# A change to a kernel

A Trainium2 kernel in raw Bass. Each change is traced through the code before it is run; then its result is given, and at the end why.

## The inputs

From the reference program:

~~~python
D_MODEL = 2048
BATCH = 1
SEQ = 256
DEPTH = 2
DEC_BATCH = 8
DEC_SEQ = 8
PAST_LEN = 2048
PAGE_SIZE = 128
N_EVEN = (DEPTH + 1) // 2
N_ODD = DEPTH // 2
EPS = 1e-6
CONV_W = 4
W_LRU = D_MODEL // 2
LRU_BLOCKS = 16
LRU_BS = W_LRU // LRU_BLOCKS
LRU_C = 8.0
H_GLA = 4
DK_GLA = D_MODEL // (4 * H_GLA)
DV_GLA = D_MODEL // (2 * H_GLA)
GLA_RANK = 16
GLA_TAU = 16.0
GLA_CHUNK = 64
_HK = H_GLA * DK_GLA
_HV = H_GLA * DV_GLA
SPLIT0 = (W_LRU, 2 * W_LRU, 2 * W_LRU + _HK, 2 * W_LRU + 2 * _HK, 2 * W_LRU + 2 * _HK + _HV, 2 * W_LRU + 2 * _HK + 2 * _HV)
IN0_COLS = 2 * W_LRU + 2 * _HK + 2 * _HV + GLA_RANK
MIX0 = W_LRU + _HV
M_PROJ = 2
D_INNER = M_PROJ * D_MODEL
H_M = 4
DH_M = D_INNER // H_M
QKV_BS = 4
M_CHUNK = 64
N_GROUPS = 4
E_PER_GROUP = 4
N_EXPERTS = N_GROUPS * E_PER_GROUP
TOP_K_FINE = 2
D_EXPERT = 256
kernel_name = 'hawk_gla_mlstm_hmoe_step'
~~~

The reference program's inputs, by name, type and shape:

~~~text
x_prompt: float32 [1, 256, 2048]
x_sample: float32 [8, 8, 2048]
state_lru_conv: float32 [1, 8, 3, 1024]
state_lru_h: float32 [1, 8, 1024]
state_gla_S: float32 [1, 8, 4, 128, 256]
state_mlstm_conv: float32 [1, 8, 3, 4096]
state_mlstm_C: float32 [1, 8, 4, 1024, 1024]
state_mlstm_n: float32 [1, 8, 4, 1024]
state_mlstm_m: float32 [1, 8, 4]
norm_mix_g: float32 [2, 2048]
norm_ffn_g: float32 [2, 2048]
norm_final_g: float32 [2048]
l0_w_in: float32 [1, 2048, 5136]
l0_lru_conv_w: float32 [1, 4, 1024]
l0_lru_conv_b: float32 [1, 1024]
l0_lru_wa: float32 [1, 16, 64, 64]
l0_lru_ba: float32 [1, 1024]
l0_lru_wx: float32 [1, 16, 64, 64]
l0_lru_bx: float32 [1, 1024]
l0_lru_lam: float32 [1, 1024]
l0_gla_wa2: float32 [1, 16, 512]
l0_gla_ba2: float32 [1, 512]
l0_gla_norm_g: float32 [1, 1024]
l0_w_out: float32 [1, 2048, 2048]
l1_w_up: float32 [1, 2048, 8192]
l1_conv_w: float32 [1, 4, 4096]
l1_conv_b: float32 [1, 4096]
l1_wq: float32 [1, 1024, 4, 4]
l1_wk: float32 [1, 1024, 4, 4]
l1_wv: float32 [1, 1024, 4, 4]
l1_w_ig: float32 [1, 12288, 4]
l1_b_ig: float32 [1, 4]
l1_w_fg: float32 [1, 12288, 4]
l1_b_fg: float32 [1, 4]
l1_skip: float32 [1, 4096]
l1_norm_g: float32 [1, 4096]
l1_w_down: float32 [1, 4096, 2048]
moe_w_rg: float32 [2, 2048, 4]
moe_b_rg: float32 [2, 4]
moe_w_re: float32 [2, 2048, 16]
moe_b_re: float32 [2, 16]
moe_w_gate: float32 [2, 16, 2048, 256]
moe_w_up: float32 [2, 16, 2048, 256]
moe_w_down: float32 [2, 16, 256, 2048]
~~~

## The kernel

This version passes the check below. Parts that the changes do not touch are left out, as marked.

~~~python
from contextlib import ExitStack, contextmanager
import concourse.bass as bass
from concourse import mybir
ALU = mybir.AluOpType
ACT = mybir.ActivationFunctionType
AX_X = mybir.AxisListType.X
F32 = mybir.dt.float32
BF16 = mybir.dt.bfloat16
I32 = mybir.dt.int32
P = 128
D = 2048
T_P = 256
B = 8
T_S = 8
T = T_P + B * T_S
TILES = [(0, 128), (128, 128), (256, 64)]
EPS = 1e-6
CW = 4
DC = D // P
W_LRU = 1024
LC = W_LRU // P
# ... lines 22 to 29 left out
IC = DI // P
DH = DI // H
HC = DH // P
NE, NG, EG = 16, 4, 4
FE = 256
CONV0 = (IN0C + 1) * T
GC = 32
# ... lines 37 to 39 left out
KPS = 4
TPB = 4
SPL = 3
ROWS72 = SPL * SPL * T_S
CAP = 64
OVER = 10
# ... lines 46 to 49 left out
PARAM_TILES = [
# ... lines 51 to 65 left out
    def __init__(self, nc, count=150):
# ... lines 67 to 75 left out
                def _(pool):
                    pool.sem_clear(range(min(numbers), max(numbers) + 1))
# ... lines 78 to 82 left out
def signal(m, name):
    yield m.signals.take()
    m.signals.held -= 1
class Mem:
    def __init__(self, nc, ctx):
        self.signals = Signals(nc)
        def sb(name, shape, dt=F32):
            return ctx.enter_context(nc.sbuf_tensor(name, shape, dt))
        self.x = sb("x_resid", [P, DC, T])
        self.xn = sb("x_norm", [P, DC * T])
        self.ring = sb("ring", [P, NSLOT * SLOT])
        self.arena = sb("arena", [P, 21600])
        self.ident = sb("ident", [P, P])
        self.identb = sb("identb", [P, P], BF16)
        self.ones = sb("ones", [P, P])
        self.causal = sb("causal", [P, P])
        self.causal32 = sb("causal32", [P, P])
        self.causal8 = sb("causal8", [64, 64])
        self.prm = sb("params", [P, len(PARAM_TILES) * P])
        self.decay = sb("decay", [P, 2 * LC])
        self.keep32 = sb("keep32", [P, T])
        self.small = sb("small", [P, 1088])
        self.rows = sb("gate_rows", [4, 7 * T])
        self.spare = sb("spare", [P, 2560])
        self.route = sb("route", [P, 2 * NE + OVER + CAP + 2 * PAIRS + 1 + 3])
# ... lines 108 to 113 left out
        self.psum = ctx.enter_context(nc.psum_tensor("psum", [P, 8, 512], F32))
        self.XN = self.xn[:, :].rearrange("p (c t) -> p c t", t=T)
def view(buf, at, *shape):
    n = 1
    for s in shape:
        n *= s
    v = buf[:, at:at + n]
    if len(shape) == 1:
        return v
    names = "abcd"[:len(shape)]
# ... lines 124 to 212 stand in the diff
        self.sq = view(m.arena, 20480, 2, T)
        self.rstd = view(m.arena, 20480 + 2 * T, T)
        self.squared, self.summed, self.root, self.normed = (
            ctx.enter_context(signal(m, name)) for name in ("squared", "summed", "root", "normed"))
    def scalar(self, act):
        for c in range(DC):
            if c >= 2:
                act.wait_ge(self.summed, c - 1)
            act.activation(self.sq[:, c % 2, :], self.m.x[:, c, :], ACT.Square).then_inc(self.squared, 1)
        act.wait_ge(self.root, 1)
        act.activation(self.rstd, self.rstd, ACT.Sqrt).then_inc(self.root, 1)
    def tensor(self, pe):
        for c in range(DC):
            pe.wait_ge(self.squared, c + 1)
            pe.matmul(self.m.psum[:, 7, 0:T], self.m.ones[:, :], self.sq[:, c % 2, :], start=(c == 0),
                      stop=(c == DC - 1)).then_inc(self.summed, 1)
    def vector(self, dve):
        dve.wait_ge(self.summed, DC)
        dve.tensor_scalar(self.rstd, self.m.psum[:, 7, 0:T], 1.0 / D, EPS, ALU.mult, ALU.add).then_inc(self.root, 1)
        dve.wait_ge(self.root, 2)
        dve.reciprocal(self.rstd, self.rstd)
        dve.drain()
        for c in range(DC):
            dve.scalar_tensor_tensor(self.out[:, c, :], self.m.x[:, c, :], param(self.m, self.gain, self.at + c),
                                     self.rstd, ALU.mult, ALU.mult).then_inc(self.normed, 1)
def linear(nc, m, weights, kc, rhs, copy_to=None, conv=None, norm=None, stored=None):
# ... lines 239 to 245 left out
    with ExitStack() as ctx:
# ... lines 247 to 253 left out
        norm = Norm(m, ctx, *norm, m.XN) if norm else None
        block = ctx.enter_context(nc.Block())
# ... lines 256 to 317 left out
        def _(dve):
            if norm:
                norm.vector(dve)
            if copy_to is not None:
                def convolve_pass(i, groups):
                    for cb in range(groups):
                        dve.wait_ge(by_act[cb], i * TPB + 2 * TPB)
                        conv.convolve(dve, (i * cbs + cb) * TPB, TPB).then_inc(by_dve[cb], 1)
# ... lines 326 to 338 left out
                        x = m.x[:, bass.ds(n, 1), :].squeeze(1)
                        dve.tensor_tensor(x, x, ps, ALU.add).then_inc(by_dve[cb], 1)
class Conv:
    def __init__(self, m, xin, xout, chunks, w_name, b_name, passes, silu, leave=0):
# ... lines 343 to 380 stand in the diff
            for k in range(count):
                c = first + k
                x, y = (v[:, bass.ds(c, 1), :].squeeze(1) for v in (self.xin, self.xout))
                w = self.m.prm[:, bass.ds(c + (self.w + j * self.chunks), 1)]
                if d == 0:
                    dve.tensor_scalar(y[:, 0:T_P], x[:, 0:T_P], w, self.m.prm[:, bass.ds(c + self.b, 1)], ALU.mult,
# ... lines 387 to 390 left out
                last = dve.scalar_tensor_tensor(ys[:, :, d:T_S], xs[:, :, 0:T_S - d], w, ys[:, :, d:T_S], ALU.mult,
# ... lines 392 to 398 left out
        def _(dve):
            for i in range(1 + B):
                end = T_P + i * T_S
                dve.tensor_copy(cols[:, i * 3 * chunks:(i + 1) * 3 * chunks].rearrange("p (r c) -> p c r", r=3),
                                xin[:, :, end - 3:end])
# ... lines 404 to 406 left out
def moe(nc, m, I, layer):
    xn = m.XN
# ... lines 409 to 411 left out
    tmp = [view(m.small, 96 + 16 * i, 3, 4) for i in range(10)]
# ... lines 413 to 418 left out
    spare, upto, moved = (view(m.small, 592 + 16 * i, NE) for i in range(3))
# ... lines 420 to 437 left out
    x_tok = view(m.arena, 8192, 3, D)
# ... lines 439 to 442 left out
    x_in = [view(m.xn, 2048, D), view(m.arena, 16384, D)]
# ... lines 444 to 455 left out
    with ExitStack() as ctx:
# ... lines 457 to 460 left out
        before = {"x_landed": [layer * 16 * (PAIRS - PAIRS // 2), layer * 16 * (PAIRS // 2)],
                  "y_stored": layer * PAIRS * 16, "y_landed": layer * 32}
# ... lines 463 to 469 left out
        norm = Norm(m, ctx, "norm_ffn_g", layer * DC, xn)
        block = ctx.enter_context(nc.Block())
# ... lines 472 to 616 left out
        def _(pe):
# ... lines 618 to 658 left out
            for j, (t0, n) in enumerate(TILES):
                for g in range(4):
# ... lines 661 to 666 left out
                    for c in range(4):
                        at = (4 * g + c) * P
# ... lines 669 to 673 left out
        def _(act):
# ... lines 675 to 677 left out
            for i in range(12):
# ... lines 679 to 681 left out
                rows = x_tok[0:n, j, :].rearrange("t (c q k) -> t q k c", c=DC, q=DC)[:, 4 * g:4 * g + 4]
# ... lines 683 to 869 left out
def store_columns(nc, m, columns, n, dram_rows):
    stage = view(m.xn, 0, 8, P)
    tiles = [(i, min(P, n - i)) for i in range(0, n, P)]
    with signal(m, "turned") as turned, signal(m, "copied") as copied, signal(m, "stored") as stored, \
            nc.Block() as block:
        @block.tensor
        def _(pe):
            for i, (a, k) in enumerate(tiles):
                pe.transpose(m.psum[0:k, i, 0:P], columns[:, a:a + k], m.ident[:, :]).then_inc(turned, 1)
        @block.scalar
        def _(act):
            for i, (a, k) in enumerate(tiles):
                act.wait_ge(turned, i + 1)
                act.copy(stage[0:k, i, :], m.psum[0:k, i, 0:P]).then_inc(copied, 1)
        @block.sync
        def _(sp):
            stores = 0
            for i, (a, k) in enumerate(tiles):
                sp.wait_ge(copied, i + 1)
                for lo, hi, rows in dram_rows:
                    f, t = max(lo, a), min(hi, a + k)
                    if f < t:
                        sp.dma_start(rows[f - lo:t - lo, :], stage[f - a:t - a, i, :]).then_inc(stored, 16)
                        stores += 1
            sp.wait_ge(stored, 16 * stores)
def first_projection(nc, m, I, O):
# ... lines 896 to 902 stand in the diff
    wa = view(m.arena, 15700, LC, P)
    wx = view(m.arena, 16800, LC, P)
    wt = view(m.arena, 18200, DC, RANK)
    r, g, a = (view(m.ring, 2560 * i, LC, T) for i in range(3))
    b, h = view(m.spare, 0, LC, T), xc
    ga = proj[:, GA:GA + LC]
    c8 = m.decay[:, 0:LC]
    tl = m.decay[:, LC:2 * LC]
    lam = m.prm[:, PCOL["l0_lru_lam"]:PCOL["l0_lru_lam"] + LC]
    h0 = m.prm[:, PCOL["state_lru_h"]:PCOL["state_lru_h"] + B * LC].rearrange("p (b c) -> p c b", b=B)
# ... lines 913 to 917 left out
    ab = view(m.spare, 0, H, T)
# ... lines 919 to 921 left out
    row_tiles = [(cols, 0, P), (cols, P, 27 * LC - P), (hl, 0, 9 * LC)]
    p_conv, s_conv = (O[n].rearrange("a b r (c p) -> (a b r c) p", p=P) for n in ("p_lru_conv", "s_lru_conv"))
    p_h, s_h = (O[n].rearrange("a b (c p) -> (a b c) p", p=P) for n in ("p_lru_h", "s_lru_h"))
    def cut(v, w):
# ... lines 926 to 944 stand in the diff
        @block.sync
# ... lines 946 to 953 stand in the diff
            for w, name in ((wa, "l0_lru_wa"), (wx, "l0_lru_wx")):
                src = I[name].rearrange("a (c two) i o -> two i (a c) o", two=2)
                sp.dma_start(w[0:64, :, 0:64], src[0]).then_inc(gates_in, 16)
                sp.dma_start(w[64:128, :, 64:128], src[1]).then_inc(gates_in, 16)
# ... lines 958 to 965 left out
            for q in range(B):
                sp.dma_start(ss[:, q, :, :], I["state_gla_S"][0, q].rearrange("h d e -> d h e")).then_inc(states_in, 16)
            sp.wait_ge(rows_kept, 3)
            n = 3 * LC
            sp.dma_start(p_conv, stage[0:n, 0, :]).then_inc(rows_stored, 16)
            sp.dma_start(s_conv[0:P - n, :], stage[n:P, 0, :]).then_inc(rows_stored, 16)
            sp.dma_start(s_conv[P - n:, :], stage[0:27 * LC - P, 1, :]).then_inc(rows_stored, 16)
            sp.dma_start(p_h, stage[0:LC, 2, :]).then_inc(rows_stored, 16)
            sp.dma_start(s_h, stage[LC:9 * LC, 2, :]).then_inc(rows_stored, 16)
            sp.wait_ge(rows_stored, 5 * 16)
            sp.wait_ge(states_in, 16 * B)
        @block.tensor
        def _(pe):
            def group(i):
                for s in range(SLOTS):
# ... lines 981 to 987 stand in the diff
                            mm = pe.matmul(m.psum[:, t, 0:T], slots[:, s, k, t * P:(t + 1) * P], m.XN[:, KPS * s + k, :],
                                           start=(s == 0 and k == 0), stop=(s == SLOTS - 1 and k == KPS - 1))
                            if s == SLOTS - 1 and k == KPS - 1:
                                mm.then_inc(w_done, 1)
                    if s < SLOTS - 1:
                        mm.then_inc(used[s], 1)
# ... lines 994 to 1001 stand in the diff
                mm = pe.matmul(m.psum[0:RANK, 4, 0:T], wt[:, k, :], m.XN[:, k, :], start=(k == 0), stop=(k == DC - 1))
            mm.then_inc(tail_done, 1)
            group(2)
            pe.wait_ge(gates_in, 64)
# ... lines 1006 to 1020 left out
            pe.wait_ge(w2_in, 16)
# ... lines 1022 to 1024 left out
            mm.then_inc(z_done, 1)
            group(7)
            group(8)
            pe.wait_ge(cols_made, 2)
            pe.wait_ge(z_made, 1)
            for i, (src, at, k) in enumerate(row_tiles):
                mm = pe.transpose(m.psum[0:k, 4, i * P:(i + 1) * P], src[:, at:at + k], m.ident[:, :])
            mm.then_inc(rows_turned, 1)
            group(9)
        @block.scalar
        def _(act):
            def keep(i):
                for t in range(TPB):
                    act.wait_ge(w_done, TPB * i + t + 1)
                    act.copy(proj[:, TPB * i + t, :], m.psum[:, t, 0:T]).then_inc(w_kept, 1)
            def sigmoid(q, dst, chunks):
                for c in chunks:
# ... lines 1042 to 1052 stand in the diff
            act.copy(proj[0:RANK, AL, :], m.psum[0:RANK, 4, 0:T]).then_inc(tail_kept, 1)
            keep(2)
            sigmoid(0, r, range(0, 4))
            keep(3)
# ... lines 1057 to 1068 left out
            act.activation(b, b, ACT.Sqrt, scale=-1.0).then_inc(om, 1)
            act.activation(ga, ga, ACT.Gelu_apprx_tanh).then_inc(ge, 1)
            keep(6)
            keep(7)
            act.wait_ge(z_made, 1)
            act.activation(ab, ab, ACT.Exp, scale=-1.0)
            act.drain()
            act.activation(ab, ab, ACT.Ln, bias=1.0).then_inc(lnd, 1)
            act.wait_ge(dd, 1)
            act.activation(qe, t1, ACT.Exp)
            act.activation(ke, t1, ACT.Exp, scale=-1.0)
            act.activation(qi, bc, ACT.Exp).then_inc(ee, 1)
            act.wait_ge(dd, 2)
            act.activation(kh, t1, ACT.Exp)
            act.activation(ebl, ebl, ACT.Exp).then_inc(ee, 1)
            keep(8)
            act.wait_ge(rows_turned, 1)
            for i, (_, _, k) in enumerate(row_tiles):
                act.copy(stage[0:k, i, :], m.psum[0:k, 4, i * P:(i + 1) * P]).then_inc(rows_kept, 1)
# ... lines 1088 to 1096 stand in the diff
            dve.tensor_tensor(c8, c8, tl, ALU.add)
            dve.drain()
            dve.tensor_scalar(c8, c8, -8.0, None, ALU.mult)
            for i in range(2):
                dve.wait_ge(w_kept, TPB * (i + 1))
                conv.convolve(dve, TPB * i, TPB).then_inc(convolved, 1)
            xa = proj[:, XA:XA + LC]
            for i in range(1 + B):
                end = T_P + i * T_S
                dve.tensor_copy(cols[:, i * 3 * LC:(i + 1) * 3 * LC].rearrange("p (r c) -> p c r", r=3),
                                xa[:, :, end - 3:end])
            dve.drain().then_inc(cols_made, 1)
            dve.wait_ge(expd, 2 + 2 * LC)
            dve.drain().then_inc(sig, 1)
            dve.tensor_tensor(g, g, xc, ALU.mult)
            dve.wait_ge(pwr, LC)
# ... lines 1113 to 1115 left out
            dve.wait_ge(pwr, 2 * LC)
# ... lines 1117 to 1167 left out
def gla(nc, m, I, O, stored):
# ... lines 1169 to 1181 left out
    rstd = view(m.small, 592, 10)
    def state(h, c):
# ... lines 1184 to 1191 left out
    with ExitStack() as ctx:
        (v_turned, v_kept, k_turned, k_kept, scored, masked, blocks_made, queries_made, keys_made, upd, taken, o_done, squared, reduced, var,
         root, inverted, intra, scaled_act, scaled_dve, turned, gated) = (ctx.enter_context(signal(m, n)) for n in names)
        block = ctx.enter_context(nc.Block())
        @block.sync
        def _(sp):
            for b in range(B):
                sp.wait_ge(taken, 8 * b + 8)
                sp.dma_start(O["s_gla_S"][0, b].rearrange("h d e -> d h e"), ss[:, b, :, :]).then_inc(stored, 16)
            sp.dma_start(O["p_gla_S"][0, 0].rearrange("h d e -> d h e"), sp_).then_inc(stored, 16)
# ... lines 1202 to 1274 left out
        def _(act):
            gg = proj[:, GG:GG + 8]
            act.activation(gg, gg, ACT.Silu)
            for j, (t0, n) in enumerate(TILES):
                bank = (5, 0, 2)[j]
# ... lines 1280 to 1301 left out
        def _(dve):
# ... lines 1303 to 1308 left out
            for h in range(H):
                dve.wait_ge(scored, h + 1)
                for j, (t0, n) in enumerate(TILES):
                    mask = m.causal8 if j == 2 else m.causal32
                    last = dve.tensor_tensor(att[0:n, h, j, 0:n], m.psum[0:n, h, j * P:j * P + n], mask[0:n, 0:n], ALU.mult)
                last.then_inc(masked, 1)
            for b in range(B):
                t0 = T_P + T_S * b
                last = dve.tensor_copy(qm[:, :, b, T_S * (b % 4):T_S * (b % 4 + 1)], qi[:, :, t0:t0 + T_S])
# ... lines 1318 to 1363 left out
def final_norm(nc, m, O):
    y = view(m.arena, 0, DC, T)
    y_tok = view(m.arena, DC * T, 3, D)
    with ExitStack() as ctx:
        norm = Norm(m, ctx, "norm_final_g", 0, y)
        turned, copied, stored = (ctx.enter_context(signal(m, n)) for n in ("turned", "copied", "stored"))
        block = ctx.enter_context(nc.Block())
        @block.tensor
        def _(pe):
            norm.tensor(pe)
            q = 0
            for j, (t0, n) in enumerate(TILES):
                for g in range(4):
                    pe.wait_ge(norm.normed, 4 * g + 4)
                    if q >= 8:
                        pe.wait_ge(copied, q - 7)
                    for c in range(4):
                        mm = pe.transpose(m.psum[0:n, q % 8, c * P:(c + 1) * P], y[:, 4 * g + c, t0:t0 + n], m.ident[:, :])
                    mm.then_inc(turned, 1)
                    q += 1
        @block.scalar
        def _(act):
            norm.scalar(act)
            q = 0
            for j, (t0, n) in enumerate(TILES):
                for g in range(4):
                    act.wait_ge(turned, q + 1)
                    act.copy(y_tok[0:n, j, g * 512:(g + 1) * 512], m.psum[0:n, q % 8, :]).then_inc(copied, 1)
                    q += 1
        @block.vector
        def _(dve):
            norm.vector(dve)
        @block.sync
        def _(sp):
            outs = [O["y_prompt"][0, 0:P, :], O["y_prompt"][0, P:T_P, :], O["y_sample"].rearrange("b t d -> (b t) d")]
            for j, (t0, n) in enumerate(TILES):
                sp.wait_ge(copied, 4 * (j + 1))
                sp.dma_start(outs[j], y_tok[0:n, j, :]).then_inc(stored, 16)
            sp.wait_ge(stored, 48)
class HeadNorm:
# ... lines 1404 to 1409 left out
        self.summed, self.centred, self.sqd, self.root = summed, centred, sqd, root
# ... lines 1411 to 1413 left out
    def sum(self, pe):
        for c in range(HC):
            mm = pe.matmul(self.m.psum[:, 6, 0:T], self.m.ones[:, :], self.x[:, c, :], start=(c == 0),
                           stop=(c == HC - 1))
        mm.then_inc(self.summed, 1)
# ... lines 1419 to 1456 left out
def gates_and_z(nc, m, I, O, conv, xm, xc, wq, wk, wv, blk, bg, bgf, u_col, m0, wc_row, ml, wcol, n0):
    NW = 3 * IC
# ... lines 1459 to 1481 left out
    with ExitStack() as ctx:
# ... lines 1483 to 1493 left out
        block = ctx.enter_context(nc.Block())
        @block.sync
        def _(sp):
# ... lines 1497 to 1508 left out
            src = I["state_mlstm_n"].rearrange("a b h (c p) -> (a b h c) p", p=P)
# ... lines 1510 to 1549 left out
        def _(pe):
# ... lines 1551 to 1597 left out
            for i, (a, k) in enumerate(row_tiles):
                bank = 7 if i < 4 else 4
# ... lines 1600 to 1617 left out
        def _(act):
# ... lines 1619 to 1648 left out
            for i, (a, k) in enumerate(row_tiles):
                bank = 7 if i < 4 else 4
# ... lines 1651 to 1662 left out
        def _(dve):
# ... lines 1664 to 1677 left out
            for o in range(QB):
                dve.wait_ge(spread, o + 1)
                dst = total if o == 0 else term
                for i, w in enumerate((wq, wk, wv)):
                    for e in range(2):
                        rows = m.psum[:, 4 + 2 * (o % 2) + e, 0:4 * NW].rearrange("p (g n) -> p g n", g=4)
# ... lines 1684 to 1735 left out
def mlstm(nc, m, I, O):
    xm = view(m.arena, 0, IC, T)
    xc = view(m.arena, IC * T, IC, T)
    conv = Conv(m, xm, xc, IC, "l1_conv_w", "l1_conv_b", IC // (2 * TPB), True, leave=1)
# ... lines 1740 to 1784 left out
    for h in range(H):
        xm_h, xc_h = xm[:, h * HC:(h + 1) * HC], xc[:, h * HC:(h + 1) * HC]
        with ExitStack() as ctx:
            expanded, prod, kept, v_kept, summed, centred, sqd, root, z_landed = (ctx.enter_context(signal(m, n)) for n in (
# ... lines 1789 to 1792 left out
            def _(sp):
                if norm:
                    norm.load_z(sp)
                    sp.wait_ge(z_landed, 16)
            @block.vector
            def _(dve):
                def keep_v(chunks):
                    for c in chunks:
                        dve.wait_ge(prod, 3 * c + 3)
                        dve.tensor_copy(xm_h[:, c, :], m.psum[:, 3 * (c % 2) + 2, 0:T]).then_inc(v_kept, 1)
                expand(dve, h, range(0, 4), expanded)
                if norm:
                    norm.centre(dve)
                expand(dve, h, range(4, HC), expanded)
                keep_v(range(HC))
                if norm:
                    norm.variance(dve)
                    norm.invert(dve)
            @block.scalar
            def _(act):
                def keep_qk(chunks):
                    for c in chunks:
                        for i, dst in enumerate((q_f, k_f)):
                            act.wait_ge(prod, 3 * c + i + 1)
                            act.activation(dst[:, c, :], m.psum[:, 3 * (c % 2) + i, 0:T], ACT.Copy,
                                           scale=1.0 if i == 0 else DH ** -0.5).then_inc(kept, 1)
                keep_qk(range(0, 3))
                if norm:
                    norm.square(act)
                keep_qk(range(3, HC))
                if norm:
                    norm.take_root(act)
# ... lines 1825 to 1869 left out
            def _(act):
                for a in range(3):
                    n = TILES[a][1]
                    act.wait_ge(arg, a + 1)
                    act.activation(s_t[a][0:n, :], s_t[a][0:n, :], ACT.Exp, scale=-1.0).then_inc(weight, 1)
# ... lines 1875 to 1916 left out
        with signal(m, "turned") as turned, signal(m, "copied") as copied, signal(m, "prompt_num") as prompt_num, \
                nc.Block() as block:
            @block.sync
            def _(sp):
                for c in range(HC - LAG):
                    sp.dma_start(c_slot[:, c, :], c_in[0, h, c]).then_inc(landed[c], 16)
                if h:
                    load_down(sp, 0)
            @block.tensor
            def _(pe):
# ... lines 1927 to 1931 left out
                for j, (t0, n) in enumerate(TILES[0:2]):
                    if j:
                        pe.wait_ge(copied, 1)
                    for c in range(HC):
                        bank = (6, 0)[j] + c // 4
# ... lines 1937 to 1946 left out
            def _(pool):
                pool.memset(ones_at, 1.0)
                pool.drain()
                pool.affine_select(ones_at, ones_at, [[-T_S, B], [1, 64]], ALU.is_ge, 0.0, base=0, channel_multiplier=0)
                pool.drain()
                pool.affine_select(ones_at, ones_at, [[T_S, B], [-1, 64]], ALU.is_ge, 0.0, base=T_S - 1,
                                   channel_multiplier=0)
            @block.scalar
            def _(act):
                for j, (t0, n) in enumerate(TILES):
                    act.wait_ge(turned, j + 1)
                    act.copy(vt[0:n, j, :], m.psum[0:n, 2 * j:2 * j + 2, :].rearrange("p a b -> p (a b)")).then_inc(copied, 1)
                for j in range(2):
                    bank = (6, 0)[j]
                    act.wait_ge(turned, 4 + j)
                    act.copy(kt[:, j, :], m.psum[:, bank:bank + 2, :].rearrange("p a b -> p (a b)")).then_inc(copied, 1)
            @block.vector
            def _(dve):
# ... lines 1965 to 1971 left out
                def split(source, rep, outer):
                    for i in range(SPL):
                        dve.tensor_copy(p16, source if i == 0 else rest)
                        dve.drain()
                        if i < SPL - 1:
                            dve.tensor_tensor(rest, source if i == 0 else rest, p16, ALU.subtract)
                        for j in range(SPL):
                            r = (i * SPL + j if outer else j * SPL + i) * T_S
                            dve.tensor_copy(rep[:, :, :, r:r + T_S], p16.rearrange("p c (b t) -> p c b t", b=B))
                        dve.drain()
# ... lines 1982 to 1991 left out
        with states as ctx:
            stored = [ctx.enter_context(signal(m, f"state_stored{c}")) for c in range(HC)]
            turned = ctx.enter_context(signal(m, "turned"))
# ... lines 1995 to 2011 left out
            def at(i, odd, each, more=0):
# ... lines 2013 to 2044 left out
            def _(pool):
                def one_sequence(b):
                    t0 = 32 * (b // 4)
                    mask = columns[:, b, t0:t0 + 32].unsqueeze(1).to_broadcast([P, HC, 32])
                    pool.tensor_tensor(q_one[b % 2], q_f[:, :, T_P + t0:T_P + t0 + 32], mask,
                                       ALU.mult).then_inc(queries, 1)
                pool.tensor_copy(columns, ones_at)
                pool.drain()
                pool.wait_ge(read, 1)
                for b in range(B):
                    if b >= 2:
                        pool.wait_ge(read, b)
                    one_sequence(b)
# ... lines 2058 to 2166 left out
        norm = HeadNorm(m, xm, xc, H - 1, summed, centred, sqd, root, z_landed)
        @block.sync
        def _(sp):
            norm.load_z(sp)
        @block.tensor
        def _(pe):
            norm.sum(pe)
            norm.sum_squares(pe)
        @block.scalar
        def _(act):
            norm.square(act)
            norm.take_root(act)
        @block.vector
        def _(dve):
            norm.centre(dve)
            norm.variance(dve)
            norm.invert(dve)
            dve.wait_ge(z_landed, 16)
            norm.apply(dve)
    store_columns(nc, m, n_new.rearrange("p b h c -> p (b h c)"), 9 * H * HC, [
        (0, H * HC, O["p_m_n"].rearrange("a b h (c p) -> (a b h c) p", p=P)),
        (H * HC, 9 * H * HC, O["s_m_n"].rearrange("a b h (c p) -> (a b h c) p", p=P))])
    linear(nc, m, I["l1_w_down"][0][(H - 1) * DH:, :], HC, lambda k: xm[:, (H - 1) * HC + k, :])
def build(nc, I, O):
# ... lines 2191 to 2197 stand in the diff
            linear(nc, m, I["l0_w_out"][0], DC, lambda k: proj[:, GA + k if k < 8 else GG + k - 8, :], stored=stored)
        moe(nc, m, I, 0)
        mlstm(nc, m, I, O)
        moe(nc, m, I, 1)
        final_norm(nc, m, O)
INS = """x_prompt x_sample state_lru_conv state_lru_h state_gla_S state_mlstm_conv state_mlstm_C state_mlstm_n
state_mlstm_m norm_mix_g norm_ffn_g norm_final_g l0_w_in l0_lru_conv_w l0_lru_conv_b l0_lru_wa l0_lru_ba l0_lru_wx
# ... lines 2205 to 2221 left out
    for name, shape in OUTS:
# ... lines 2223 to 2226 left out
~~~

## The check

Each version is built for the chip and then run in the instruction-level simulator with its race detector on. The run must end, and the outputs must be finite and agree with the reference within bounds. A version can fail by a data race, a semaphore race, a deadlock, NaN or inf, wrong values, a read of memory that it has not written, or a refusal by the build. The simulator fills memory that was never written with NaN and refuses most reads of bytes that still belong to an earlier tile. The race detector takes semaphore waits and drains, with what follows from them, as order. Queue order serves between TensorE's matmuls and transposes, except in the row-tile case below; on another engine it does not order a compute instruction's write after an earlier compute instruction's read, whatever the distance. It also counts as data races, when nothing orders them, two engines on one PSUM bank and 32-partition quadrant, reads included; two matmuls from different row tiles of one tiling mode into one bank and quadrant; and two Pool instructions in which different Q7 cores both read or both write the same 16 partitions, the cores being counted from each operand's start partition. A wait on an engine's compute instruction covers its earlier compute instructions. Most reads of SBUF or PSUM bytes last written under another tensor's name are refused, padding included.

## Change 1, to the kernel above

~~~diff
--- before.py
+++ after.py
@@ -124,89 +124,45 @@
     return v.rearrange(f"p ({' '.join(names)}) -> p {' '.join(names)}", **dict(zip(names[1:], shape[1:])))
 def param(m, name, i=0):
     return m.prm[:, PCOL[name] + i:PCOL[name] + i + 1]
-def setup(nc, m, I):
-    x_tok = view(m.arena, 0, 3, D)
-    prow = view(m.arena, 3 * D, len(PARAM_TILES), P)
-    with signal(m, "rows_in") as rows_in, signal(m, "consts") as consts, signal(m, "turned") as turned, \
-            signal(m, "copied") as copied, nc.Block() as block:
-        @block.sync
-        def _(sp):
-            sp.dma_start(x_tok[:, 0:2, :], I["x_prompt"].rearrange("a (j p) d -> p (a j) d", p=P)).then_inc(rows_in, 16)
-            sp.dma_start(x_tok[0:64, 2, :], I["x_sample"].rearrange("b t d -> (b t) d")).then_inc(rows_in, 16)
-            for i, tile in enumerate(PARAM_TILES):
-                at = 0
-                for name, k in tile:
-                    src = I[name]
-                    letters = " ".join("abcd"[:len(src.shape)])
-                    src = src.rearrange(f"{letters} -> ({letters})") if len(src.shape) > 1 else src
-                    sp.dma_start(prow[at:at + k, i, :], src.rearrange("(k p) -> k p", p=P)).then_inc(rows_in, 16)
-                    at += k
-        @block.gpsimd
-        def _(pool):
-            pool.memset(m.ones[:, :], 1.0)
-            pool.memset(m.causal32[:, :], 1.0)
-            pool.drain()
-            pool.affine_select(m.ident[:, :], m.ones[:, :], [[1, P]], ALU.is_equal, 0.0, base=0, channel_multiplier=-1)
-            pool.affine_select(m.causal[:, :], m.ones[:, :], [[1, P]], ALU.is_ge, 0.0, base=0, channel_multiplier=-1)
-            pool.drain()
-            pool.affine_select(m.causal32[:, :].rearrange("p (a b) -> p a b", b=GC),
-                               m.causal[:, :].rearrange("p (a b) -> p a b", b=GC),
-                               [[-GC, P // GC], [0, GC]], ALU.is_ge, 0.0, base=0, channel_multiplier=1)
-            pool.affine_select(m.causal8[:, :].rearrange("p (a b) -> p a b", b=T_S),
-                               m.causal[0:64, 0:64].rearrange("p (a b) -> p a b", b=T_S),
-                               [[-T_S, B], [0, T_S]], ALU.is_ge, 0.0, base=0, channel_multiplier=1)
-            pool.memset(m.keep32[:, :], 1.0)
-            pool.drain()
-            pool.memset(m.keep32[:, 0:T_P:GC], 0.0)
-            pool.memset(m.keep32[:, T_P:T:T_S], 0.0)
-            pool.tensor_copy(m.identb[:, :], m.ident[:, :])
-            pool.drain().then_inc(consts, 1)
-        @block.tensor
-        def _(pe):
-            pe.wait_ge(consts, 1)
-            pe.wait_ge(rows_in, 16 * (2 + sum(len(t) for t in PARAM_TILES)))
-            for c in range(DC):
-                if c >= 8:
-                    pe.wait_ge(copied, c - 7)
-                for j, (t0, n) in enumerate(TILES):
-                    last = pe.transpose(m.psum[:, c % 8, t0:t0 + n], x_tok[0:n, j, c * P:(c + 1) * P],
-                                        m.ident[0:n, 0:n])
-                last.then_inc(turned, 1)
-            for i, tile in enumerate(PARAM_TILES):
-                k = sum(n for _, n in tile)
-                pe.wait_ge(copied, DC - 8 + i + 1)
-                pe.transpose(m.psum[:, i, 0:k], prow[0:k, i, :], m.ident[0:k, 0:k]).then_inc(turned, 1)
-        @block.scalar
-        def _(act):
-            for c in range(DC):
-                act.wait_ge(turned, c + 1)
-                act.copy(m.x[:, c, :], m.psum[:, c % 8, 0:T]).then_inc(copied, 1)
-            for i, tile in enumerate(PARAM_TILES):
-                k = sum(n for _, n in tile)
-                act.wait_ge(turned, DC + i + 1)
-                act.copy(m.prm[:, i * P:i * P + k], m.psum[:, i, 0:k]).then_inc(copied, 1)
-        @block.vector
-        def _(dve):
-            dve.wait_ge(consts, 1)
-            count = m.route[:, 2 * NE:2 * NE + OVER]
-            dve.tensor_tensor_scan(count, m.ones[:, 0:OVER], m.ones[:, 0:OVER], 0.0, ALU.mult, ALU.add)
-            dve.tensor_tensor_scan(m.route[:, 0:NE], m.ones[:, 0:NE], m.ones[:, 0:NE], 0.0, ALU.mult, ALU.add)
-            dve.drain()
-            dve.tensor_scalar(count, count, -1.0, None, ALU.add)
-            dve.tensor_scalar(m.route[:, NE:2 * NE], m.route[:, 0:NE], -float(CAP), float(CAP * NE), ALU.mult, ALU.add)
-            dve.drain()
-            dve.tensor_scalar(m.route[:, 0:NE], m.route[:, 0:NE], float(CAP), -float(CAP + 1), ALU.mult, ALU.add)
-            rank_in, first, token = (m.route[:, a:a + n] for a, n in ((42, CAP), (42 + CAP, 27), (69 + CAP, 3)))
-            dve.tensor_tensor_scan(rank_in, m.ones[:, 0:CAP], m.ones[:, 0:CAP], 0.0, ALU.mult, ALU.add)
-            dve.tensor_tensor_scan(first, m.ones[:, 0:27], m.ones[:, 0:27], 0.0, ALU.mult, ALU.add)
-            dve.tensor_reduce(token[:, 0:1], m.causal[:, :], AX_X, ALU.add)
-            dve.drain()
-            dve.tensor_scalar(rank_in, rank_in, -1.0, None, ALU.add)
-            dve.tensor_scalar(first, first, float(CAP), -float(CAP), ALU.mult, ALU.add)
-            dve.tensor_scalar(token[:, 0:1], token[:, 0:1], -1.0, float(P), ALU.mult, ALU.add)
-            dve.drain()
-            for j in (1, 2):
-                dve.tensor_scalar(token[:, j:j + 1], token[:, 0:1], float(P * j), None, ALU.add)
+def constants(m, pool, consts):
+    pool.memset(m.ones[:, :], 1.0)
+    pool.memset(m.causal32[:, :], 1.0)
+    pool.drain()
+    pool.affine_select(m.ident[:, :], m.ones[:, :], [[1, P]], ALU.is_equal, 0.0, base=0, channel_multiplier=-1)
+    pool.affine_select(m.causal[:, :], m.ones[:, :], [[1, P]], ALU.is_ge, 0.0, base=0, channel_multiplier=-1)
+    pool.drain()
+    pool.affine_select(m.causal32[:, :].rearrange("p (a b) -> p a b", b=GC),
+                       m.causal[:, :].rearrange("p (a b) -> p a b", b=GC),
+                       [[-GC, P // GC], [0, GC]], ALU.is_ge, 0.0, base=0, channel_multiplier=1)
+    pool.affine_select(m.causal8[:, :].rearrange("p (a b) -> p a b", b=T_S),
+                       m.causal[0:64, 0:64].rearrange("p (a b) -> p a b", b=T_S),
+                       [[-T_S, B], [0, T_S]], ALU.is_ge, 0.0, base=0, channel_multiplier=1)
+    pool.memset(m.keep32[:, :], 1.0)
+    pool.drain()
+    pool.memset(m.keep32[:, 0:T_P:GC], 0.0)
+    pool.memset(m.keep32[:, T_P:T:T_S], 0.0)
+    pool.tensor_copy(m.identb[:, :], m.ident[:, :])
+    pool.drain().then_inc(consts, 1)
+def route_tables(m, dve):
+    count = m.route[:, 2 * NE:2 * NE + OVER]
+    dve.tensor_tensor_scan(count, m.ones[:, 0:OVER], m.ones[:, 0:OVER], 0.0, ALU.mult, ALU.add)
+    dve.tensor_tensor_scan(m.route[:, 0:NE], m.ones[:, 0:NE], m.ones[:, 0:NE], 0.0, ALU.mult, ALU.add)
+    dve.drain()
+    dve.tensor_scalar(count, count, -1.0, None, ALU.add)
+    dve.tensor_scalar(m.route[:, NE:2 * NE], m.route[:, 0:NE], -float(CAP), float(CAP * NE), ALU.mult, ALU.add)
+    dve.drain()
+    dve.tensor_scalar(m.route[:, 0:NE], m.route[:, 0:NE], float(CAP), -float(CAP + 1), ALU.mult, ALU.add)
+    rank_in, first, token = (m.route[:, a:a + n] for a, n in ((42, CAP), (42 + CAP, 27), (69 + CAP, 3)))
+    dve.tensor_tensor_scan(rank_in, m.ones[:, 0:CAP], m.ones[:, 0:CAP], 0.0, ALU.mult, ALU.add)
+    dve.tensor_tensor_scan(first, m.ones[:, 0:27], m.ones[:, 0:27], 0.0, ALU.mult, ALU.add)
+    dve.tensor_reduce(token[:, 0:1], m.causal[:, :], AX_X, ALU.add)
+    dve.drain()
+    dve.tensor_scalar(rank_in, rank_in, -1.0, None, ALU.add)
+    dve.tensor_scalar(first, first, float(CAP), -float(CAP), ALU.mult, ALU.add)
+    dve.tensor_scalar(token[:, 0:1], token[:, 0:1], -1.0, float(P), ALU.mult, ALU.add)
+    dve.drain()
+    for j in (1, 2):
+        dve.tensor_scalar(token[:, j:j + 1], token[:, 0:1], float(P * j), None, ALU.add)
 class Norm:
     def __init__(self, m, ctx, gain, at, out):
         self.m, self.gain, self.at, self.out = m, gain, at, out
@@ -343,38 +299,49 @@
         self.m, self.xin, self.xout, self.chunks, self.passes, self.silu = m, xin, xout, chunks, passes, silu
         self.w, self.b = PCOL[w_name], PCOL[b_name]
         self.leave = leave
+    def load_state(self, sp, state, rows, state_in):
+        sp.dma_start(rows[0:24, :], state.rearrange("a b r d -> (a b r) d")).then_inc(state_in, 16)
+    def turn_state(self, pe, rows, bank, turned):
+        half = min(self.chunks, 16)
+        for c in range(self.chunks):
+            mm = pe.transpose(self.m.psum[:, bank + c // half, (c % half) * 24:(c % half) * 24 + 24],
+                              rows[0:24, c * P:(c + 1) * P], self.m.ident[0:24, 0:24])
+        mm.then_inc(turned, 1)
+    def spread_bias(self, dve):
+        n = self.chunks
+        dve.tensor_copy(self.xout[:, :, T_P:T],
+                        self.m.prm[:, self.b:self.b + n].unsqueeze(2).to_broadcast([P, n, B * T_S]))
+        dve.drain()
+    def add_state(self, dve, bank, tmp):
+        m, n, half = self.m, self.chunks, min(self.chunks, 16)
+        new = self.xout[:, :, T_P:T].rearrange("p c (b t) -> p c b t", b=B)
+        for j in range(CW - 1):
+            k = CW - 1 - j
+            for g in range(n // half):
+                st = m.psum[:, bank + g, 0:24 * half].rearrange("p (c b r) -> p c b r", b=B, r=3)
+                w = m.prm[:, self.w + j * n + g * half:self.w + j * n + (g + 1) * half]
+                part = tmp[:, g * half:(g + 1) * half, :, 0:k]
+                for r in range(k):
+                    dve.tensor_tensor(part[:, :, :, r], st[:, :, :, j + r],
+                                      w.unsqueeze(2).to_broadcast([P, half, B]), ALU.mult)
+            dve.drain()
+            dve.tensor_tensor(new[:, :, :, 0:k], new[:, :, :, 0:k], tmp[:, :, :, 0:k], ALU.add)
+            dve.drain()
     def begin(self, nc, state, rows, tmp):
-        m, n, half = self.m, self.chunks, min(self.chunks, 16)
+        m = self.m
         with signal(m, "state_in") as state_in, signal(m, "turned") as turned, nc.Block() as block:
             @block.sync
             def _(sp):
-                sp.dma_start(rows[0:24, :], state.rearrange("a b r d -> (a b r) d")).then_inc(state_in, 16)
+                self.load_state(sp, state, rows, state_in)
             @block.tensor
             def _(pe):
                 pe.wait_ge(state_in, 16)
-                for c in range(n):
-                    mm = pe.transpose(m.psum[:, c // half, (c % half) * 24:(c % half) * 24 + 24],
-                                      rows[0:24, c * P:(c + 1) * P], m.ident[0:24, 0:24])
-                mm.then_inc(turned, 1)
+                self.turn_state(pe, rows, 0, turned)
             @block.vector
             def _(dve):
-                new = self.xout[:, :, T_P:T].rearrange("p c (b t) -> p c b t", b=B)
-                dve.tensor_copy(self.xout[:, :, T_P:T],
-                                m.prm[:, self.b:self.b + n].unsqueeze(2).to_broadcast([P, n, B * T_S]))
-                dve.drain()
+                self.spread_bias(dve)
                 dve.wait_ge(turned, 1)
-                for j in range(CW - 1):
-                    k = CW - 1 - j
-                    for g in range(n // half):
-                        st = m.psum[:, g, 0:24 * half].rearrange("p (c b r) -> p c b r", b=B, r=3)
-                        w = m.prm[:, self.w + j * n + g * half:self.w + j * n + (g + 1) * half]
-                        part = tmp[:, g * half:(g + 1) * half, :, 0:k]
-                        for r in range(k):
-                            dve.tensor_tensor(part[:, :, :, r], st[:, :, :, j + r],
-                                              w.unsqueeze(2).to_broadcast([P, half, B]), ALU.mult)
-                    dve.drain()
-                    dve.tensor_tensor(new[:, :, :, 0:k], new[:, :, :, 0:k], tmp[:, :, :, 0:k], ALU.add)
-                    dve.drain()
+                self.add_state(dve, 0, tmp)
     def convolve(self, dve, first, count):
         for j in reversed(range(CW)):
             d = CW - 1 - j
@@ -896,7 +863,12 @@
     proj = view(m.arena, 0, IN0C + 1, T)
     xc = view(m.arena, CONV0, LC, T)
     conv = Conv(m, proj[:, XA:XA + LC], xc, LC, "l0_lru_conv_w", "l0_lru_conv_b", 1, False)
-    conv.begin(nc, I["state_lru_conv"], view(m.arena, 18200, W_LRU), view(m.ring, 0, LC, B, 3))
+    x_tok = view(m.arena, 0, 3, D)
+    prow = view(m.arena, 3 * D, len(PARAM_TILES), P)
+    state_rows = view(m.arena, 18460, W_LRU)
+    squares = view(m.spare, 0, D)
+    rstd = view(m.arena, 21120, T)
+    rstd_tok = view(m.small, 1040, 3)
     GROUPS, SLOTS = IN0C * P // 512, 4
     w_p = I["l0_w_in"][0][:, 0:IN0C * P].rearrange("(g k p) n -> p g k n", k=KPS, p=P)
     slots = view(m.ring, 8192, SLOTS, KPS, 512)
@@ -926,19 +898,31 @@
         return (v[:, :, 0:T_P].rearrange("p h (c l) -> p h c l", l=GC) if w == 0 else
                 v[:, :, T_P:T].rearrange("p h (c l) -> p h c l", l=T_S))
     names = """w_done w_kept convolved blank gates_in tail_in tail_done tail_kept negs expd prod sig pwr om lru_done ge cols_made
-    rows_turned rows_kept rows_stored w2_in z_done z_made lnd dd ee states_in""".split()
+    rows_turned rows_kept rows_stored w2_in z_done z_made lnd dd ee states_in
+    consts conv_in conv_turned prm_turned prm_kept x_turned x_kept squared var root inverted spread normed""".split()
     with ExitStack() as ctx:
         def sem(name):
             return ctx.enter_context(signal(m, name))
         landed = [sem(f"w_landed{s}") for s in range(SLOTS)]
         used = [sem(f"w_used{s}") for s in range(SLOTS - 1)]
+        x_in = [sem(f"x_in{j}") for j in range(3)]
+        prm_in = [sem(f"params_in{i}") for i in range(len(PARAM_TILES))]
         (w_done, w_kept, convolved, blank, gates_in, tail_in, tail_done, tail_kept, negs, expd, prod, sig, pwr, om, lru_done,
-         ge, cols_made, rows_turned, rows_kept, rows_stored, w2_in, z_done, z_made, lnd, dd, ee, states_in) = (
-            sem(n) for n in names)
-        norm = Norm(m, ctx, "norm_mix_g", 0, m.XN)
+         ge, cols_made, rows_turned, rows_kept, rows_stored, w2_in, z_done, z_made, lnd, dd, ee, states_in,
+         consts, conv_in, conv_turned, prm_turned, prm_kept, x_turned, x_kept, squared, var, root, inverted, spread,
+         normed) = (sem(n) for n in names)
         block = ctx.enter_context(nc.Block())
+        def load_params(engine, i):
+            at = 0
+            for name, k in PARAM_TILES[i]:
+                src = I[name]
+                letters = " ".join("abcd"[:len(src.shape)])
+                src = src.rearrange(f"{letters} -> ({letters})") if len(src.shape) > 1 else src
+                engine.dma_start(prow[at:at + k, i, :], src.rearrange("(k p) -> k p", p=P)).then_inc(prm_in[i], 16)
+                at += k
         @block.gpsimd
         def _(pool):
+            constants(m, pool, consts)
             pool.memset(wa, 0.0)
             pool.memset(wx, 0.0)
             pool.drain().then_inc(blank, 1)
@@ -946,8 +930,15 @@
         def _(sp):
             def load(i, s):
                 sp.dma_start(slots[:, s, :, :], w_p[:, s, :, i * 512:(i + 1) * 512]).then_inc(landed[s], 16)
+            for j in range(2):
+                sp.dma_start(x_tok[:, j, :], I["x_prompt"][0, j * P:(j + 1) * P, :]).then_inc(x_in[j], 16)
+            sp.dma_start(x_tok[0:64, 2, :], I["x_sample"].rearrange("b t d -> (b t) d")).then_inc(x_in[2], 16)
+            load_params(sp, 1)
             for s in range(SLOTS):
                 load(0, s)
+            for i in range(2, len(PARAM_TILES)):
+                load_params(sp, i)
+            conv.load_state(sp, I["state_lru_conv"], state_rows, conv_in)
             sp.dma_start(wt, I["l0_w_in"][0][:, IN0C * P:IN0].rearrange("(k p) n -> p k n", p=P)).then_inc(tail_in, 16)
             sp.dma_start(wa2[0:RANK, :], I["l0_gla_wa2"].rearrange("a r n -> (a r) n")).then_inc(w2_in, 16)
             sp.wait_ge(blank, 1)
@@ -981,7 +972,7 @@
                     pe.wait_ge(landed[s], 16 * i + 16)
                     for k in range(KPS):
                         if i == 0:
-                            pe.wait_ge(norm.normed, KPS * s + k + 1)
+                            pe.wait_ge(normed, KPS * s + k + 1)
                         for t in range(TPB):
                             if i and s == 0 and k == 0:
                                 pe.wait_ge(w_kept, TPB * (i - 1) + t + 1)
@@ -994,8 +985,38 @@
             def gates(q, w, chunks):
                 for c in chunks:
                     pe.matmul(m.psum[:, 4 + c % 4, 0:T], w[:, c, :], xc[:, c, :], start=True, stop=True).then_inc(prod, 1)
-            norm.tensor(pe)
+            def turn_params(i):
+                k = sum(n for _, n in PARAM_TILES[i])
+                pe.wait_ge(prm_in[i], 16 * len(PARAM_TILES[i]))
+                pe.transpose(m.psum[:, i // 4, (i % 4) * P:(i % 4) * P + k], prow[0:k, i, :],
+                             m.ident[0:k, 0:k]).then_inc(prm_turned, 1)
+            pe.wait_ge(consts, 1)
+            for c in range(DC):
+                if c >= 3:
+                    pe.wait_ge(x_kept, c - 2)
+                    pe.wait_ge(normed, c - 2)
+                for j, (t0, n) in enumerate(TILES):
+                    if c == 0:
+                        pe.wait_ge(x_in[j], 16)
+                    last = pe.transpose(m.psum[:, 4 + c % 3, t0:t0 + n], x_tok[0:n, j, c * P:(c + 1) * P],
+                                        m.ident[0:n, 0:n])
+                last.then_inc(x_turned, 1)
+                if c == 0:
+                    turn_params(0)
+                if c == 2:
+                    pe.wait_ge(inverted, 1)
+                    for j, (t0, n) in enumerate(TILES):
+                        mm = pe.matmul(m.psum[:, 2, t0:t0 + n], rstd_tok[0:n, j:j + 1].to_broadcast([n, P]),
+                                       m.ident[0:n, 0:n], start=True, stop=True)
+                    mm.then_inc(spread, 1)
+                if c == 8:
+                    for i in range(1, len(PARAM_TILES)):
+                        turn_params(i)
+            pe.wait_ge(conv_in, 16)
+            conv.turn_state(pe, state_rows, 7, conv_turned)
+            pe.wait_ge(prm_kept, len(PARAM_TILES))
             group(0)
+            pe.wait_ge(x_kept, DC)
             group(1)
             pe.wait_ge(tail_in, 16)
             for k in range(DC):
@@ -1042,11 +1063,28 @@
                     act.wait_ge(prod, q * LC + c + 1)
                     act.activation(dst[:, c, :], m.psum[:, 4 + c % 4, 0:T], ACT.Sigmoid,
                                    bias=param(m, ("l0_lru_ba", "l0_lru_bx")[q], c)).then_inc(expd, 1)
+            def keep_params(i):
+                k = sum(n for _, n in PARAM_TILES[i])
+                act.wait_ge(prm_turned, i + 1)
+                act.copy(m.prm[:, i * P:i * P + k], m.psum[:, i // 4, (i % 4) * P:(i % 4) * P + k]).then_inc(prm_kept, 1)
+            load_params(act, 0)
+            for j, (t0, n) in enumerate(TILES):
+                act.wait_ge(x_in[j], 16)
+                act.activation(squares[0:n, :], x_tok[0:n, j, :], ACT.Square,
+                               accum_out=rstd_tok[0:n, j:j + 1]).then_inc(squared, 1)
+            keep_params(0)
+            act.wait_ge(var, 1)
+            act.activation(rstd_tok, rstd_tok, ACT.Sqrt).then_inc(root, 1)
+            for c in range(DC):
+                act.wait_ge(x_turned, c + 1)
+                act.copy(m.x[:, c, :], m.psum[:, 4 + c % 3, 0:T]).then_inc(x_kept, 1)
+                if c == 8:
+                    for i in range(1, len(PARAM_TILES)):
+                        keep_params(i)
             act.wait_ge(negs, 1)
             act.activation(tl, tl, ACT.Exp, scale=-1.0).then_inc(expd, 1)
             act.drain()
             act.activation(tl, tl, ACT.Ln, bias=1.0).then_inc(expd, 1)
-            norm.scalar(act)
             keep(0)
             keep(1)
             act.wait_ge(tail_done, 1)
@@ -1088,9 +1126,28 @@
             keep(9)
         @block.vector
         def _(dve):
+            dve.memset(rstd_tok, 0.0)
+            dve.wait_ge(consts, 1)
+            route_tables(m, dve)
+            dve.wait_ge(squared, 3)
+            dve.tensor_scalar(rstd_tok, rstd_tok, 1.0 / D, EPS, ALU.mult, ALU.add).then_inc(var, 1)
+            dve.wait_ge(root, 1)
+            dve.reciprocal(rstd_tok, rstd_tok)
+            dve.drain().then_inc(inverted, 1)
+            dve.wait_ge(spread, 1)
+            dve.tensor_copy(rstd, m.psum[:, 2, 0:T])
+            dve.wait_ge(prm_kept, 1)
+            dve.drain()
+            for c in range(DC):
+                dve.wait_ge(x_turned, c + 1)
+                dve.scalar_tensor_tensor(m.XN[:, c, :], m.psum[:, 4 + c % 3, 0:T], param(m, "norm_mix_g", c), rstd,
+                                         ALU.mult, ALU.mult).then_inc(normed, 1)
+            dve.wait_ge(prm_kept, len(PARAM_TILES))
             dve.scalar_tensor_tensor(tl, lam, -1.0, lam, ALU.mult, ALU.max)
             dve.drain().then_inc(negs, 1)
-            norm.vector(dve)
+            conv.spread_bias(dve)
+            dve.wait_ge(conv_turned, 1)
+            conv.add_state(dve, 7, view(m.ring, 0, LC, B, 3))
             dve.wait_ge(expd, 2)
             dve.tensor_scalar(c8, lam, -1.0, 0.0, ALU.mult, ALU.max)
             dve.drain()
@@ -2191,7 +2248,6 @@
     with ExitStack() as ctx:
         m = Mem(nc, ctx)
         proj = view(m.arena, 0, IN0C + 1, T)
-        setup(nc, m, I)
         first_projection(nc, m, I, O)
         with signal(m, "states_stored") as stored:
             gla(nc, m, I, O, stored)
~~~

### Trace

1. The diff, in order.
- `setup` is removed. `constants(m, pool, consts)` and `route_tables(m, dve)` keep its Pool and DVE parts. Its own block, with the barrier that closed it, goes.
- `Conv.begin` is split into `load_state`, `turn_state` (now with a `bank`), `spread_bias` and `add_state`.
- `first_projection` gains `x_tok` (arena 0), `prow` (arena 6144), `state_rows` (arena 18460), `squares` (spare 0), `rstd` (arena 21120) and `rstd_tok` (small 1040, 3 wide).
- New semaphores: `consts` to `normed`, `x_in[0..2]`, `prm_in[i]`. The `Norm` object goes.
- SP loads x, parameter tile 1, the weight slots, then tiles 2 and up, then the convolution state. ACT loads tile 0.
- PE transposes x into bank 4 + c % 3, parameters into bank i // 4 and the convolution state into bank 7; a matmul puts the spread root into bank 2.
- ACT squares with `accum_out`, keeps parameters and copies x. DVE does memset, tables, rstd, XN and the convolution state.
- `build` drops `setup(nc, m, I)`.

2. Arena space. IN0C is (2048 + 1024 + 2048) / 128 = 40, so `proj` spans 0 to 13120 and `xc` 13120 to 15680. `wa` ends at 16724, `wx` at 17824, `wt` at 18456. `state_rows` spans 18460 to 19484 and `rstd` 21120 to 21440, inside 21600. Among the printed views only `x_tok` and `prow` overlap `proj`. `proj` is first written by `keep(0)` after `act.wait_ge(w_done, TPB * i + t + 1)`, and `group(0)` follows every transpose of `x_tok` and `prow` on PE. ACT's own squaring reads precede those transposes' effect on XN through `squared` and `inverted`. This closes.

3. Deadlock? PE at c = 0 waits `x_in[j]` and then, in `turn_params(0)`, `prm_in[0]`; ACT issues those DMAs first of all. ACT then squares three times, waits `prm_turned` 1, and waits `var` 1. DVE gives `var` after `squared` 3. ACT gives `root`, DVE gives `inverted`, and PE at c = 2 passes and gives `spread`. DVE needs `prm_kept` 1, which ACT gave before `root`. At c = 3 PE waits `x_kept` 1 and `normed` 1, both reachable. At c = 8 PE turns the other parameter tiles, whose loads on SP have no wait before them; ACT keeps them after x chunk 8. At c = 15 the waits are `x_kept` 13 and `normed` 13. Then `conv_in` 16 and `prm_kept` at its full count are reachable. No cycle appears.

4. The first DVE line is `dve.memset(rstd_tok, 0.0)`. ACT writes the same bytes with `accum_out=rstd_tok[0:n, j:j + 1]`. Which wait orders ACT after the memset? Before the first square ACT issues `load_params(act, 0)` and then `act.wait_ge(x_in[j], 16)`. `x_in[0]` is raised by an SP DMA which waits on nothing. The memset raises no semaphore, and DVE's first increment on this path is `var`, itself after `squared` 3. In the other direction DVE waits `consts` only after the memset, so nothing orders the memset before or after ACT's accumulator write. Two engines write rows 0 to 127 of column 0 unordered. In time the memset will almost surely come first, since a DMA's fixed cost is about 2 µs, but the detector takes only waits and drains as order. This is a data race.

5. The x chunks in PSUM. `last.then_inc(x_turned, 1)` frees chunk c in bank 4 + c % 3. ACT reads it: `act.wait_ge(x_turned, c + 1)`, `act.copy(m.x[:, c, :], m.psum[:, 4 + c % 3, 0:T])`. DVE reads the same bank and all four quadrants: `dve.wait_ge(x_turned, c + 1)` and the `scalar_tensor_tensor` from `m.psum[:, 4 + c % 3, 0:T]`. Is one read ordered after the other?
 - c = 0, bank 4: ACT reaches its copy after `root`. DVE's read follows `root`, `inverted`, `spread` and `prm_kept` 1. None of these follows ACT's copy of chunk 0, because the `root` increment and `prm_kept` 1 both come before it.
 - c = 3, bank 4 again: PE waits `x_kept` 1 and `normed` 1, so the rewriting is safe, but after `x_turned` 4 both readers go together.
 - c = 15, bank 4: the same, with `x_turned` 16.
 DVE never waits `x_kept` and ACT never waits `normed`. The Trainium skill's PSUM page says ScalarE and VectorE reads of one bank and quadrant collide, reads against reads included, and that colliding reads return wrong data. The check counts this as a data race.

6. Parameters in PSUM. `turn_params(i)` writes bank i // 4, so tiles 0 to 3 share bank 0. The parameter list is left out, but rows named in printed code (32 + 32 + 16 norm gains, 32 + 8 + 8 + 8 + 8 + 64 LRU, 128 + 32 for the mLSTM convolution) sum to 368, so there are at least three tiles. At c = 8 PE writes tile 1, raises `prm_turned` to 2, and goes on to tile 2 after `prm_in[2]` alone. ACT meanwhile may run `keep_params(1)`, reading bank 0 columns 128 and up. No wait on `prm_kept` separates them, so a PE write and an ACT read can meet on one bank. The removed code put each tile in a bank of its own; this is a third race.

7. Other places. The spread is `rstd_tok[0:n, j:j + 1].to_broadcast([n, P])` as stationary and the identity as moving, giving [128, n] with rstd of token t0 + t in each column: right values. Its three `start=True` matmuls write disjoint columns of bank 2 and accumulate nothing. `group(0)` overwrites banks 0 to 3 after `normed` and `prm_kept`, so bank 2's DVE copy and the parameter copies are finished by then.

8. Column 2 of `rstd_tok` on rows 64 to 127 is written only by the memset, so `Sqrt` over all rows reads written bytes. `ident` is waited for through `consts` on PE. `route_tables` waits `consts` too. The convolution state in bank 7 is read by DVE after `conv_turned`; its weights are in place after `prm_kept` at full count. The tail in bank 4 comes after `pe.wait_ge(x_kept, DC)`, with `normed` 16 already met in `group(0)`. These close.

9. Legality. `accum_out` on ACTIVATE, DMAs issued from ACT and broadcast source patterns are ordinary forms, and DVE's `scalar_tensor_tensor` has one PSUM tensor input. Each new semaphore has its increments from one engine or one group of DMAs waited for in full, so no semaphore race shows.

10. Weighing. Every value computed looks right, and the waits reach their counts. The order does not hold: the memset against the accumulator write is met first, the ACT and DVE reads of one bank recur for all sixteen chunks, and the parameter bank adds another. The first two are unordered on every schedule, so the forecast is a failure by data race.

Verdict before the run: it fails with a data race (chance of passing: 4 in 100).

### Result

The version failed with a data race.

~~~text
RaceCondition: Single-core race (core 0)
WRITE(small) without proper synchronization with prior op WRITE(small) which is DVE instruction #1, but this WRITE is only synchronized with DVE instructions through #0.
Prior Instruction I-1286 : DVE Memset out=[dt.float32@small_set+1040:[[1088, 128], [1, 3]]] mode=Const constant=0 
Current Instruction I-1081 : ACT Activation wait:S[signal7]>=16 out=[dt.float32@spare_set:[[2560, 128], [1, 2048]], dt.float32@small_set+1040:[[1088, 128], [1, 1]]] in=[dt.float32@arena_set:[[21600, 128], [1, 2048]], 0, 1, 0] func=ActivationFunctionType.Square  update:S[signal49]++1
~~~

## Trying a fix

Step 4 found it: I-1286 (DVE #1) is the memset at `small` 1040; I-1081 is the first square, waiting only `signal7>=16`. Repair orders memset first through `var`. Steps 5 and 6 need `x_kept` and `prm_kept` waits; repeated writes of `squares` need drains.

~~~diff
--- before.py
+++ after.py
@@ -1012,4 +1012,5 @@
                 if c == 8:
                     for i in range(1, len(PARAM_TILES)):
+                        pe.wait_ge(prm_kept, i)
                         turn_params(i)
             pe.wait_ge(conv_in, 16)
@@ -1069,10 +1070,12 @@
                 act.copy(m.prm[:, i * P:i * P + k], m.psum[:, i // 4, (i % 4) * P:(i % 4) * P + k]).then_inc(prm_kept, 1)
             load_params(act, 0)
+            act.wait_ge(var, 1)
             for j, (t0, n) in enumerate(TILES):
                 act.wait_ge(x_in[j], 16)
+                act.drain()
                 act.activation(squares[0:n, :], x_tok[0:n, j, :], ACT.Square,
                                accum_out=rstd_tok[0:n, j:j + 1]).then_inc(squared, 1)
             keep_params(0)
-            act.wait_ge(var, 1)
+            act.wait_ge(var, 2)
             act.activation(rstd_tok, rstd_tok, ACT.Sqrt).then_inc(root, 1)
             for c in range(DC):
@@ -1127,5 +1130,5 @@
         @block.vector
         def _(dve):
-            dve.memset(rstd_tok, 0.0)
+            dve.memset(rstd_tok, 0.0).then_inc(var, 1)
             dve.wait_ge(consts, 1)
             route_tables(m, dve)
@@ -1140,5 +1143,5 @@
             dve.drain()
             for c in range(DC):
-                dve.wait_ge(x_turned, c + 1)
+                dve.wait_ge(x_kept, c + 1)
                 dve.scalar_tensor_tensor(m.XN[:, c, :], m.psum[:, 4 + c % 3, 0:T], param(m, "norm_mix_g", c), rstd,
                                          ALU.mult, ALU.mult).then_inc(normed, 1)
~~~

The memset raises `var` to 1 before ACT squares, and the variance raises it to 2 before the root. DVE reads each x bank after ACT, and PE rewrites the parameter bank after ACT's copy. The new waits form no cycle: ACT copies chunk 8 before it needs tile 1, and tile 1 needs only `prm_kept` 1. The remaining risk is a left-out view that overlaps `state_rows` or `rstd`; a pass is likely. Chance of passing: 77 in 100.

The patched version passed the check.

The pass confirms the `var` order between memset and squares, with the bank waits; no hunk was tested alone, and the patched version was not run on a chip. It cures the fault. DVE gives up reading a chunk beside ACT's copy, and PE waits for each parameter copy. The drain before the first square orders nothing needed. "`squares` need drains" is too strong: `act.wait_ge(squared, j)` from the second square on would order them too.

## Why change 1 failed

The deciding rule is the stated check: only waits and drains, with what follows from them, order two engines, so a wait on an input DMA that itself waits on nothing says nothing of DVE. Before the change `Norm` summed squares on PE, so no memset shared bytes with an accumulator. DVE read `self.m.x` rather than the x banks, and each parameter tile had a bank of its own.

On a chip a late memset would erase a sum of squares. The memset waits on nothing printed, while the squares sit behind a DMA with about 2 µs of fixed cost on the Trainium skill's DMA page, so it likely lands first, though nothing guarantees it. Chip harm from this pair is not settled (not run).

The trace in hindsight. The forecast was right. Step 4 decided it and named the exact pair. Step 8 has a false "only": rows 64 to 127 of column 2 are said to be "written only by the memset", but `dve.tensor_scalar(rstd_tok, rstd_tok, 1.0 / D, EPS, ...)` rewrites all rows before `Sqrt`; its conclusion stands. Step 6 recounts to 368, which at 128 rows a tile needs at least three tiles; the list itself is left out.

The faults of steps 5 and 6 were not reported, as the run stopped at the first; the patched version orders both. No step looked at the three ACT squares writing the same bytes of `squares`, which the patched version separates by drains; no run shows whether the check would have reported that.

To carry over. When set-up work is merged into a block where other engines start at once, check that waits and drains lead, directly or through other engines, from each buffer-clearing memset to the next engine's use of those bytes; a wait on an input DMA does not, unless that DMA was itself issued after a wait or an explicit drain that covers the memset. Check also that the accesses of two engines to one PSUM bank and quadrant, reads included, are ordered.
